# A change to a kernel

A Trainium2 kernel in raw Bass. Each change is traced through the code before it is run; then its result is given, and at the end why.

## The inputs

From the reference program:

~~~python
D_MODEL = 1024
BATCH = 1
SEQ = 256
DEPTH = 2
N_MIXERS = 2
N_POOL_LAYERS = (DEPTH + 1) // 2
N_DN_LAYERS = DEPTH // 2
RMS_EPS = 1e-6
POOL_WINDOWS = (2, 4, 8, 16)
POOL_GROUPS = len(POOL_WINDOWS)
POOL_GROUP_DIM = D_MODEL // POOL_GROUPS
DN_HEAD_DIM = 128
DN_HEADS = D_MODEL // DN_HEAD_DIM
DN_KEY_DIM = DN_HEADS * DN_HEAD_DIM
DN_CONV = 4
DN_CHUNK = 64
DN_IN_DIM = 4 * DN_KEY_DIM + 2 * DN_HEADS
DENSE_FF = 2816
N_EXPERTS = 8
TOP_K = 2
EXPERT_FF = 3584
DEPTH_2 = 1
MEM_LEN = 256
HD = 64
SB_HEADS = 8
FOX_HEADS = 8
MEM_HEADS = 4
MEM_HD = 128
D_SB = SB_HEADS * HD
D_FOX = FOX_HEADS * HD
D_MEM = MEM_HEADS * MEM_HD
N_BRANCH = 3
D_FF = 4 * D_MODEL
BLOCK_Q = 128
EPS = 1e-6
NEG_INF = -1e30
SPLITS = (D_SB, D_SB, D_SB, D_FOX, D_FOX, D_FOX, FOX_HEADS, D_MEM, N_BRANCH * D_MODEL)
D_IN = sum(SPLITS)
_drawn_inputs = setup_inputs
def setup_inputs(seed=0):
    out = dict(first_inputs(seed))
    for name, value in second_inputs(seed + 1).items():
        if name != "x":
            out[name + "_2"] = value
    return out
def setup_inputs(seed=0):
    import zlib
    import numpy as np
    out = dict(_drawn_inputs(seed))
    spreads = {}
    factors = {'g_mix_norm_2': 5.423,
     'g_mem_norm_2': 8.0,
     'g_fox_q_2': 8.0,
     'g_fox_k_2': 8.0,
     'g_mem_q_2': 8.0,
     'g_mem_k_2': 8.0,
     'g_mlp_norm_2': 9.36}
    for name, (base, spread) in spreads.items():
        noise = np.random.default_rng([zlib.crc32(name.encode()), seed]).standard_normal(out[name].shape)
        drawn = base * np.exp(spread * noise) if base else spread * noise
        out[name] = __import__('jax').numpy.asarray(drawn.astype(out[name].dtype))
    for name, factor in factors.items():
        out[name] = (out[name] * factor).astype(out[name].dtype)
    return out
~~~

## The kernel

This version passes the check below. Parts that the changes do not touch are left out, as marked.

~~~python
from contextlib import ExitStack
import numpy as np
import concourse.bass as bass
from concourse import mybir
F32 = mybir.dt.float32
FR = mybir.dt.float32r
I32 = mybir.dt.int32
ALU = mybir.AluOpType
ACT = mybir.ActivationFunctionType
AX = mybir.AxisListType.X
P = 128
D = 1024
S = 256
NT = S // P
KD = D // P
CB = 512
KC = 4
EPS = 1e-6
# ... lines 19 to 82 left out
    def block(name, w, c0, n, rows, k0=0, first_sizes=()):
# ... lines 84 to 101 left out
    for hf, (f0, blocks) in enumerate(FF_HALVES):
# ... lines 103 to 129 left out
    for hf in range(2):
# ... lines 131 to 139 left out
def build(nc, t, out):
    with ExitStack() as ctx:
        def sb(name, shape, dt=F32):
            return ctx.enter_context(nc.sbuf_tensor(name, shape, dt))
        def sem(name):
            return ctx.enter_context(nc.semaphore(name))
# ... lines 146 to 158 left out
        small = sb("small", [P, 336])
# ... lines 160 to 163 left out
        def at(name, shape, off, dt=F32):
            return nc.alloc_sbuf_tensor_at(name, shape, dt, offset=area + int(off * 1024))
        hid1 = at("hid1", [P, 16, S], 0, FR)
        hid2 = at("hid2", [P, 16, S], 16, FR)
# ... lines 168 to 203 left out
        mem_sq = at("mem_sq", [P, D], 0)
        h_sq = at("h_sq", [P, D], 16)
# ... lines 206 to 223 left out
        hs = small[:, 144:208].rearrange("p (a b) -> p a b", a=4)
        st = small[:, 208:272].rearrange("p (a b) -> p a b", a=16)
        dnv = small[:, 80:336].rearrange("p (a b) -> p a b", a=16)
        (V_BETA, V_X, V_M, V_E, V_G, V_GC, V_GL, V_EGC, V_EKD, V_SS, _, V_R, _, V_TMP, _, V_EA) = range(16)
# ... lines 228 to 236 left out
        NORMS = ("n0", "n1", "n2", "n3", "mm", "fin", "m2", "m3")
        def cells(tag, j):
            c = 8 * NORMS.index(tag) + 2 * j
            return small[:, c:c + 2]
# ... lines 241 to 245 left out
        for _, _, _, kc, n in pieces:
            stream.append((t["tiles"][_at:_at + P * kc * n].rearrange("(p x) -> p x", p=P), kc, n))
            _at += P * kc * n
        HEADED = {"mk": (k_memT, 128, "mem_k"), "sbq": (q_sbT, 0, None), "sbk": (k_sbT, 0, None),
                  "fxq": (q_foxT, 64, "fox_q"), "fxk": (k_foxT, 64, "fox_k"), "mq": (q_memT, 128, "mem_q")}
        KEPT = {"mv": v_mem, "sbv": v_sb, "fxv": v_fox}
        NORMED = [n for n in ("mk", "fxq", "fxk", "mq")]
# ... lines 253 to 256 left out
        WIDTH = {"sb": SB_HD, "fx": SB_HD, "mm": MEM_HD}
        QUERY_TILES = {"fx": (slice(0, P), slice(P, 3 * P)), "mm": (slice(0, S), slice(S, 2 * S))}
        O_OF = {"sb": o_sb, "fx": o_fox, "mm": o_mem}
# ... lines 260 to 273 left out
        tp_free = {"A": sem("tp_free_act"), "D": sem("tp_free_dve")}
        acc_free = {"A": sem("acc_free_act"), "D": sem("acc_free_dve")}
# ... lines 276 to 288 stand in the diff
        route_act = sem("route_act")
        route_dve = sem("route_dve")
        items_ready = sem("items_ready")
# ... lines 292 to 304 left out
        moe_done = sem("moe_done")
        mem_loaded = sem("mem_loaded")
# ... lines 307 to 312 stand in the diff
        sb_l = sem("sb_l")
        sb_sp = sem("sb_sp")
# ... lines 315 to 321 left out
        small_act = sem("small_act")
        small_dve = sem("small_dve")
# ... lines 324 to 331 left out
        rs_ready = sem("rs_ready")
        block = ctx.enter_context(nc.Block())
# ... lines 334 to 344 left out
        def _(pe):
# ... lines 346 to 353 left out
            def result(name):
                _, _, owner, n = batch_of[name]
                pe.wait_ge(tp_free[owner], n)
# ... lines 357 to 363 left out
            def tile(name, j, a1, a2, turned=None, ready=None, mid=None):
                banks, n, tiles = group_of[name][0], cbs[name][2], tiles_of[name]
                i, kc = tiles[j], stream[tiles[j]][1]
                k0 = sum(stream[q][1] for q in tiles[:j])
                assert i == len(tiles_done)
                tiles_done.append(i)
                s = i % SPL
                pe.wait_ge(split_hi, i + 1)
                if turned:
                    result((turned, (k0 + kc - 1) // 2))
                if ready:
                    ready(k0 + kc - 1)
                for tt in range(NT):
                    for k in range(kc):
                        ch = k0 + k
                        b1 = w_hi[:, s, k * n:k * n + n]
                        o = banks[tt][:, 0:n]
                        x1 = a1[:, ch, tt * P:tt * P + P]
                        x2 = a2[:, ch, tt * P:tt * P + P]
                        nc.tensor.matmul(o, x1, b1, start=j == 0 and k == 0, stop=False)
                        nc.tensor.matmul(o, x2, b1, start=False, stop=False)
                    if mid and tt == 0:
                        mid()
                pe.wait_ge(split_lo, i + 1)
                for tt in range(NT):
                    for k in range(kc):
                        b2 = w_lo[:, s, k * n:k * n + n]
                        x1 = a1[:, k0 + k, tt * P:tt * P + P]
                        last = nc.tensor.matmul(banks[tt][:, 0:n], x1, b2, start=False,
                                                stop=j == len(tiles) - 1 and k == kc - 1)
                last.then_inc(used, 1)
# ... lines 395 to 453 left out
            def deltanet():
# ... lines 455 to 474 left out
                for c in range(1, 8):
# ... lines 476 to 486 left out
                    if c == 2:
                        pe.wait_ge(small_dve, 2)
# ... lines 489 to 498 left out
                    if c == 7:
                        pe.wait_ge(rs_ready, 1)
# ... lines 501 to 593 left out
                nc.tensor.matmul(b[:, 0:8], C("before"), sel[0], start=True, stop=True)
                nc.tensor.matmul(b[:, 8:16], C("ones"), sel[0], start=True, stop=False)
                nc.tensor.matmul(b[:, 8:16], C("before"), sel[1], start=False, stop=True)
# ... lines 597 to 701 left out
            def second_block():
                def turn_heads(name):
                    if HEADED[name][1]:
                        pe.wait_ge(h_scaled, NORMED.index(name) + 1)
# ... lines 706 to 807 left out
                for br, (o, done) in enumerate(((o_sb, ("out", HEADS2.index(("sb", 7)))), (o_fox, ("out", HEADS2.index(("fx", 7)))),
                                                 (o_mem, ("out", HEADS2.index(("mm", 3)))))):
                    result(done)
                    for j in range(2):
                        b = tp_bank(("oT", br, j), "D")
                        for k in range(2):
                            for tt in range(NT):
                                ch = 2 * j + k
# ... lines 816 to 833 left out
                tile(out1, 1, xT1, xT2, mid=lambda: turn_norm("m3", h, (0,), (acc_free["D"], added(out0))))
                for hf in range(2):
                    def turn(b):
                        pe.wait_ge(relu_sq, 2 * (4 * hf + b + 1))
                        for tt in range(NT):
                            bk = tp_bank((("fhid", hf, b), tt), "D")
# ... lines 840 to 842 left out
                    if hf == 0:
                        up0, up1 = ("f_up", 0, 0), ("f_up", 0, 1)
                        begin(up0, "A")
                        tile(up0, 0, xT1, xT2, turned="m3")
                        turn_norm("m3", h, (1,), (acc_free["D"], 0, added(out1)))
                        begin(up1, "A")
                        tile(up1, 0, xT1, xT2)
                        tile(up0, 1, xT1, xT2, turned="m3")
                        tile(up1, 1, xT1, xT2)
                        turn(0)
                    for b in range(0 if hf else 2, 4):
# ... lines 854 to 866 stand in the diff
                for j in range(2):
                    ch = 2 * g + j
                    nc.tensor.matmul(b[:, j * S:j * S + S], pool_u[:, 0, ch * P:ch * P + P], pool_m[:, 0, g, :],
                                     start=True, stop=False)
                    last = nc.tensor.matmul(b[:, j * S + P:j * S + S], pool_u[:, 1, ch * P:ch * P + P],
                                            pool_m[:, 1, g, P:S], start=False, stop=True)
                last.then_inc(tp_done, 1)
            def pool_out(c):
# ... lines 875 to 880 left out
                result(("pool", 2 * c + 1))
                s = i % SPL
                for tt in range(NT):
                    for w in range(2):
                        for k in range(2):
                            ch = 4 * c + 2 * w + k
# ... lines 887 to 894 left out
            gemm(("pool_in", 0), "A", xT1, xT2, ready=lambda ch: pe.wait_ge(x_split, ch + 1))
# ... lines 896 to 910 left out
            tile(gate0, 0, xT1, xT2, turned="n1")
# ... lines 912 to 914 left out
            tile(gate0, 1, xT1, xT2, turned="n1")
            tile(up0, 1, xT1, xT2)
            for hf, (f0, blocks) in enumerate(FF_HALVES):
# ... lines 918 to 926 left out
                down0, down1 = ("down", hf, 0), ("down", hf, 1)
# ... lines 928 to 941 left out
        def _(sp):
            def load(tiles):
                for i in tiles:
# ... lines 945 to 947 left out
                    sp.dma_start(raw[:, i % RAW, 0:kc * n], src).then_inc(landed[i % RAW], 16)
# ... lines 949 to 961 left out
            sp.dma_start(row[:], t["rows"].broadcast_to((P, N_ROW))).then_inc(setup, 16)
# ... lines 963 to 972 left out
            sp.wait_ge(items_ready, 1)
            last = sp.value_load(item_i[0:1, 13:14], min_val=NE - 1, max_val=MAX_ITEMS - 1)
            def load_item(i, end):
                now = sp.value_load(item_i[0:1, bass.ds(i, 1)], min_val=0, max_val=NE - 1)
                after = sp.value_load(item_i[0:1, bass.ds(i + 1, 1)], min_val=0, max_val=NE - 1)
                for j in range(RAW, end):
# ... lines 979 to 981 left out
                    sp.wait_ge(items_ready, 1)
# ... lines 983 to 994 left out
        def _(act):
            act.wait_ge(first_in, 16)
            told = {}
            state = {"split": 0, "limit": NA, "own": 0, "hi": 0}
            def tell(ins, signal):
                told[signal] = told.get(signal, 0) + 1
                ins.then_inc(signal, 1)
                act.wait_ge(signal, told[signal])
            def own(ins):
                tell(ins, a_own)
            def split_to(n):
                n = min(n, state["limit"])
                for i in range(state["split"], n):
                    _, kc, w = stream[i]
# ... lines 1009 to 1019 left out
            def batch(name):
                b, n, _, _ = batch_of[name]
# ... lines 1022 to 1025 left out
                act.wait_ge(acc_free["D"], group_of[name][3])
            def norm_squares(tag, src, squares_to=None):
# ... lines 1028 to 1040 stand in the diff
                for p in [2 * half + q for half in halves for q in range(2)]:
                    b = batch((tag, p))
# ... lines 1043 to 1046 left out
                    for j in range(2):
                        tell(nc.scalar.activation(xT1[:, 2 * p + j, :], b[:, j * S:j * S + S], ACT.Copy,
                                                  scale=G(gain, step * (2 * p + j))), hi_out)
            def transition(tag, gain, end, complete):
                split_to(end + 1)
                norm_turn(tag, gain, halves=(0,))
                split_to(end + 3)
                complete()
# ... lines 1055 to 1061 stand in the diff
            def keep(name, dst):
                tell(nc.scalar.activation(dst, batch(name)[:, :].rearrange("p (a b) -> p a b", a=4), ACT.Copy),
                     tp_free["A"])
            def deltanet():
                def conv(c):
                    for j in range(2):
                        b = batch(("conv", c, j))
                        for k in range(2):
                            ch = 4 * c + 2 * j + k
                            tell(nc.scalar.activation(qkvT[ch // 8][:, ch % 8, :], b[:, k * S:k * S + S], ACT.Copy,
                                                      scale=G("conv", 4 * ch + 3)), hi_out)
                    for j in range(2):
                        result(("conv", c, j))
                        ch = 4 * c + 2 * j
                        x = qkvT[ch // 8][:, ch % 8:ch % 8 + 2, :]
                        tell(nc.scalar.activation(x, x, ACT.Silu), silu_done)
                for c in range(8):
                    banks = after(("dn_in", c))
                    if c < 6:
# ... lines 1081 to 1084 left out
                        norm_used("n2")
                        for tt in range(NT):
                            tell(nc.scalar.activation(xn[:, c % 2, tt * CB:tt * CB + CB], banks[tt][:, :], ACT.Copy,
                                                      scale=root("n2", tt)), acc_free["A"] if tt else a_own)
                    else:
                        for tt in range(NT):
                            tell(nc.scalar.activation(z_s[:, tt, (c - 6) * CB:(c - 5) * CB], banks[tt][:, :], ACT.Silu,
                                                      scale=root("n2", tt)), acc_free["A"] if tt else a_own)
                    if c == 1:
                        result("ba")
                        own(nc.scalar.activation(dnv[:, V_BETA, :], dnv[:, V_BETA, :], ACT.Exp, scale=-1.0))
                        own(nc.scalar.activation(dnv[:, V_EA, 0:8], R("alog"), ACT.Exp))
                        act.wait_ge(small_dve, 1)
                        own(nc.scalar.activation(dnv[:, V_E, :], dnv[:, V_E, :], ACT.Exp))
                        tell(nc.scalar.activation(dnv[:, V_E, :], dnv[:, V_E, :], ACT.Ln, bias=1.0), small_act)
                    if 1 <= c <= 6:
                        conv(c - 1)
                    if c == 4:
                        for m in range(2):
# ... lines 1104 to 1113 stand in the diff
                    for tt in range(NT):
                        for hg in range(2):
                            keep((n, tt, hg), dst[:, tt, 4 * hg:4 * hg + 4, :])
                for tt in range(NT):
                    for hg in range(2):
                        act.wait_ge(dec_min, 2 * tt + hg + 1)
                        x = buf["dec", tt, hg][:, :, :]
                        tell(nc.scalar.activation(x, x, ACT.Exp), dec_exp)
# ... lines 1122 to 1127 left out
                for tt in range(NT):
                    for hg in range(2):
                        keep(("vnew", tt, hg), buf["X", tt, hg][:, :, :])
                    if tt == 0:
                        for hg in range(2):
# ... lines 1133 to 1148 stand in the diff
                    b = batch(("gather", half))
                    tell(nc.scalar.activation(xT1[:, 4 * half:4 * half + 4, 0:P],
# ... lines 1151 to 1158 left out
                    split(j, 0)
                act.wait_ge(mem_loaded, 32)
# ... lines 1161 to 1169 stand in the diff
                    def split_until(j):
                        for k in range(at_[0], j):
# ... lines 1172 to 1206 left out
                act.wait_ge(moe_done, 1)
            def second_block():
# ... lines 1209 to 1215 stand in the diff
                    norm_used(norm)
                    if name in KEPT:
                        for tt in range(NT):
                            tell(nc.scalar.activation(KEPT[name][:, tt, :], banks[tt][:, :], ACT.Copy,
                                                      scale=root(norm, tt)), acc_free["A"] if tt else a_own)
                        return
                    x = xn[:, STAGE[name], :]
                    for tt in range(NT):
                        tell(nc.scalar.activation(x[:, tt * CB:tt * CB + CB], banks[tt][:, :], ACT.Copy,
                                                  scale=root(norm, tt)), acc_free["A"] if tt else a_own)
                    if name != "mk":
                        head_roots(name)
                def head_roots(name):
                    x = xn[:, STAGE[name], :]
                    if name in NORMED:
                        q = NORMED.index(name)
                        if q:
# ... lines 1233 to 1246 stand in the diff
                    if name in HEADED and prev[c % 2]:
                        split_to(group_of["b_in", name][1] + SPL - 1)
                        result(("heads", prev[c % 2], 1))
                    if name in HEADED:
                        prev[c % 2] = name
                    if c == 1:
                        split_to(group_of["b_in", name][1] + SPL - 1)
                        act.wait_ge(fox_dve, 1)
                        own(nc.scalar.activation(fx[:, F_E, :], fx[:, F_E, :], ACT.Exp))
                        tell(nc.scalar.activation(fx[:, F_E, :], fx[:, F_E, :], ACT.Ln, bias=1.0), fox_act)
                    headed(name)
                def scores(u):
                    kind, hh = HEADS2[u]
                    x = heads_in[:, u % 8, :]
                    if kind == "sb":
                        if u >= 8:
                            result(("out", u - 8))
# ... lines 1264 to 1300 left out
                for c in range(2):
                    for br in range(3):
# ... lines 1303 to 1307 left out
                        for tt in range(NT):
                            tell(nc.scalar.activation(gate2[:, tt, :], banks[tt][:, :], ACT.Sigmoid,
                                                      scale=root("m2", tt)), acc_free["A"] if tt else a_own)
# ... lines 1311 to 1318 left out
                for hf in range(2):
# ... lines 1320 to 1324 left out
                    for b in range(4):
# ... lines 1326 to 1328 left out
                        for tt in range(NT):
                            tell(nc.scalar.activation(gate_s[:, tt, :], banks[tt][:, :], ACT.Relu,
                                                      scale=root("m3", tt)), acc_free["A"] if tt else a_own)
# ... lines 1332 to 1336 left out
            def x_high(k):
                act.wait_ge(x_in[(k >= 2) + (k >= 4)], 16)
                nc.scalar.activation(xT1[:, k, :], x_T[:, k, :], ACT.Copy, scale=G("mix0", k)).then_inc(hi_out, 1)
                told[hi_out] = told.get(hi_out, 0) + 1
            for k in range(KD):
                x_high(k)
# ... lines 1343 to 1349 stand in the diff
                for tt in range(NT):
                    tell(nc.scalar.activation(pool_u[:, tt, c * CB:c * CB + CB], banks[tt][:, :], ACT.Copy,
                                              scale=root("n0", tt)), acc_free["A"] if tt else a_own)
# ... lines 1353 to 1356 left out
            transition("n1", "ffn0", group_of["pool_out", 1][1], lambda: act.wait_ge(h_done, 4))
            norm_used("n1")
# ... lines 1359 to 1361 left out
            for hf, (f0, blocks) in enumerate(FF_HALVES):
                nb = len(blocks)
                def hidden(b):
                    for tt in range(NT):
                        bk = batch((("hid", hf, b), tt))
                        n = cbs["up", hf, b][2] // P
                        tell(nc.scalar.activation(hid1[:, 4 * b:4 * b + n, tt * P:tt * P + P],
                                                  bk[:, 0:n * P].rearrange("p (k c) -> p k c", k=n), ACT.Copy), hi_out)
                for b in range(nb):
# ... lines 1371 to 1375 left out
                    for tt in range(NT):
                        tell(nc.scalar.activation(gate_s[:, tt, 0:n], banks[tt][:, 0:n], ACT.Silu, scale=root("n1", tt)),
# ... lines 1378 to 1382 left out
            transition("n2", "mix1", group_of["down", 1, 1][1],
                       lambda: act.wait_ge(acc_free["D"], group_of["down", 1, 1][3]))
# ... lines 1385 to 1390 stand in the diff
            told = {}
            state = {"split": 0, "limit": NA, "own": 0, "hi": 0, "sq": 0, "rs": 0, "acc": 0}
            def tell(ins, signal):
                told[signal] = told.get(signal, 0) + 1
                ins.then_inc(signal, 1)
                dve.wait_ge(signal, told[signal])
            def own(ins):
                tell(ins, d_own)
            def split_to(n):
                n = min(n, state["limit"])
                for i in range(state["split"], n):
                    _, kc, w = stream[i]
# ... lines 1403 to 1410 left out
                return banks
# ... lines 1412 to 1431 stand in the diff
                    if gain is None:
# ... lines 1433 to 1444 left out
            def transition(tag, gain, end, add):
                split_to(end + 1)
                norm_turn(tag, gain, halves=(0,))
# ... lines 1448 to 1457 stand in the diff
            def batch(name):
                b, n, owner, m = batch_of[name]
                assert owner == "D" and m == told.get(tp_free["D"], 0) + 1, name
                dve.wait_ge(tp_done, n)
                return b
            def narrow_batch(name, cols):
                n = cols.stop - cols.start
                tell(nc.vector.tensor_copy(narrow_T[0:n, :], batch((name, "T"))[0:n, 0:S]), tp_free["D"])
# ... lines 1466 to 1476 stand in the diff
                def conv(c):
                    for j in range(2):
                        b = batch(("conv", c, j))
                        high(2)
                        for back in range(1, CONV):
                            for k in range(2):
                                dve.wait_ge(d_own, told[d_own] - (back > 1))
                                ch = 4 * c + 2 * j + k
                                o = qkvT[ch // 8][:, ch % 8, back:S]
                                end = k == 1 and back == CONV - 1
                                nc.vector.scalar_tensor_tensor(
                                    out=o, in0=b[:, k * S:k * S + S - back], scalar=G("conv", 4 * ch + 3 - back),
                                    in1=o, op0=ALU.mult, op1=ALU.add).then_inc(tp_free["D"] if end else d_own, 1)
                                told[tp_free["D"] if end else d_own] += 1
                        dve.wait_ge(d_own, told[d_own])
                        dve.wait_ge(tp_free["D"], told[tp_free["D"]])
                state["limit"] = cbs["dn_in", 7][1]
                for c in range(8):
                    split_to(group_of["dn_in", c][1] + SPL - 1)
                    if c == 0:
# ... lines 1497 to 1500 left out
                        tell(nc.vector.tensor_tensor(wide(V_BETA), ba[:, :, 0, :], roots, ALU.mult), tp_free["D"])
# ... lines 1502 to 1505 left out
                        dve.wait_ge(small_act, 1)
# ... lines 1507 to 1509 left out
                        tell(nc.vector.scalar_tensor_tensor(out=wide(V_G), in0=wide(V_M), scalar=-1.0,
                                                            in1=dnv[:, V_EA, 0:8].unsqueeze(1).broadcast_to((P, NT, 8)),
                                                            op0=ALU.mult, op1=ALU.mult), small_dve)
                    if c == 6:
                        b = batch("ssq")
                        tell(nc.vector.tensor_scalar(dnv[:, V_SS:V_SS + 2, :].rearrange("p m (t h) -> p m t h", t=NT),
                                                     b[:, 0:32].rearrange("p (t m h) -> p m t h", t=NT, m=2),
                                                     EPS, None, ALU.add), tp_free["D"])
                        tell(nc.vector.memset(small[:, 70:71], 0.0), small_dve)
                    if 1 <= c <= 6:
                        conv(c - 1)
                    if c == 2:
                        b = batch("gc")
                        own(nc.vector.tensor_copy(dnv[:, V_GC:V_GC + 2, :], b[:, 0:32].rearrange("p (a b) -> p a b", a=2)))
                        tell(nc.vector.tensor_tensor(dnv[:, V_EKD, :], b[:, 16:32], dnv[:, V_GC, :], ALU.subtract),
                             tp_free["D"])
                        tell(nc.vector.memset(small[:, 70:71], 0.0), small_dve)
                    if c == 5:
# ... lines 1528 to 1544 stand in the diff
                    return m.unsqueeze(1).broadcast_to((P, 4, P))
                def level(l, tt, hg):
# ... lines 1547 to 1580 left out
                for tt in range(NT):
# ... lines 1582 to 1599 left out
                    for hg in range(2):
                        o = xn[:, tt, hg * CB:hg * CB + CB].rearrange("p (a b) -> p a b", a=4)
                        if tt:
                            tell(nc.vector.tensor_tensor(o, bank4(("o", tt, hg)), o, ALU.add), tp_free["D"])
                        else:
                            tell(nc.vector.tensor_copy(o, bank4(("o", tt, hg))), tp_free["D"])
                        tell(nc.vector.memset(small[:, 70:71], 0.0), o_done)
                state["limit"] = NA
# ... lines 1608 to 1615 stand in the diff
                        (P, HEADS, P)), ALU.mult), xn_done)
                split_to(cbs["dn_in", 7][1] + 1)
# ... lines 1618 to 1620 left out
            def experts():
                norm_turn("n3", "ffn1")
                dve.wait_ge(gain_in, 16)
# ... lines 1624 to 1630 stand in the diff
                     tp_free["D"])
                own(nc.vector.tensor_tensor(lg, lg, R("router_b").unsqueeze(1).broadcast_to((P, NT, NE)), ALU.add))
                jlt = C("jlt").rearrange("p (a b) -> p a b", a=NE)
                jlt2 = jlt.unsqueeze(1).broadcast_to((P, NT, NE, NE))
                big, tie = (rt[:, q:q + NT * NE, :].rearrange("p (t a) b -> p t a b", t=NT) for q in (R_BIG, R_TIE))
                other = lg.unsqueeze(2).broadcast_to((P, NT, NE, NE))
                this = lg.unsqueeze(3).broadcast_to((P, NT, NE, NE))
# ... lines 1638 to 1640 left out
                own(nc.vector.tensor_tensor(big, big, tie, ALU.add))
                own(nc.vector.tensor_reduce(rt[:, R_RANK:R_RANK + 2, :], big, AX, ALU.add))
# ... lines 1643 to 1645 left out
                tell(nc.vector.tensor_tensor(rt[:, R_EXP:R_EXP + 2, :], lg,
                                             rt[:, R_MAX, 0:2].unsqueeze(2).broadcast_to((P, NT, NE)), ALU.subtract),
# ... lines 1648 to 1688 left out
                for q, table in ((R_BIG, item_pos), (R_TIE, item_gate)):
                    x = rt[:, q:q + NT * more, :].rearrange("p (t r) e -> p t r e", t=NT)
                    own(nc.vector.tensor_tensor(x, table[:, :, 0:NE].unsqueeze(2).broadcast_to((P, NT, more, NE)),
                                                ind.unsqueeze(1).broadcast_to((P, NT, more, NE)), ALU.mult))
                    own(nc.vector.tensor_reduce(table[:, :, NE:NE + more], x, AX, ALU.add))
                own(nc.vector.tensor_scalar(item_pos[:, :, NE:NE + more], item_pos[:, :, NE:NE + more], float(P), None,
# ... lines 1695 to 1705 left out
                def split(j, i):
                    dve.wait_ge(m_hi, i * MT + (j + 1))
                    nc.vector.tensor_tensor(w_lo[:, j % SPL, :], raw[:, j % RAW, :], w_hi[:, j % SPL, :],
# ... lines 1709 to 1715 stand in the diff
                    reads = [0]
                    def split_until(j):
# ... lines 1718 to 1720 left out
                    def read(ins):
                        reads[0] += 1
                        ins.then_inc(m_read, 1)
# ... lines 1724 to 1735 left out
                    for f in range(FB):
# ... lines 1737 to 1748 left out
                        if f == FB - 2:
                            picks = [0]
                            def done(ins):
                                picks[0] += 1
                                ins.then_inc(m_pick, 1)
# ... lines 1754 to 1767 left out
                for tt in range(NT):
                    dve.wait_ge(m_tp, n * M_BANKS + (tt + 1))
                    hh = h[:, tt, CB:D]
                    ins = nc.vector.tensor_tensor(hh, tp[tt][:, :], hh, ALU.add)
                    if tt:
                        tell(ins, moe_done)
                    else:
                        own(ins)
            def second_block():
# ... lines 1777 to 1783 stand in the diff
                def headed(name):
                    dst, size, gain = HEADED[name]
                    if size:
                        q = NORMED.index(name)
                        n = NT * CB // size
                        dve.wait_ge(h_square, 2 * (q + 1))
                        own(nc.vector.tensor_reduce(hs[:, 0, 0:n], head_sq[:, :, :].rearrange(
                            "p t (a b) -> p (t a) b", b=size), AX, ALU.add))
# ... lines 1792 to 1800 stand in the diff
                def turned(name):
                    dst, size, gain = HEADED[name]
                    for j in range(2):
                        b = batch(("heads", name, j))[:, :].rearrange("p (a b) -> p a b", a=2)
                        o = dst[:, 2 * j:2 * j + 2, :]
                        tell(nc.vector.tensor_scalar(o, b, G(gain), None, ALU.mult) if size
# ... lines 1807 to 1813 stand in the diff
                    split_to(group_of["b_in", name][1] + SPL - 1)
                    if c == 2:
                        b = batch("cumf")
                        tell(nc.vector.tensor_copy(fx[:, F_CUM, :], b[:, 0:16]), tp_free["D"])
                    if c == 0:
                        turned("mk")
                    elif B_IN[c - 1][0] in HEADED:
                        turned(B_IN[c - 1][0])
                    if c == 1:
                        wide = lambda v: fx[:, v, :].rearrange("p (t h) -> p t h", t=NT)
                        b = narrow_batch("forget", FORGET)
                        tell(nc.vector.tensor_tensor(wide(F_NLF), b[:, 0:16].rearrange("p (t h) -> p t h", t=NT),
                                                     cells("m2", 2).unsqueeze(2).broadcast_to((P, NT, 8)), ALU.mult),
                             tp_free["D"])
                        own(nc.vector.tensor_tensor(wide(F_NLF), wide(F_NLF),
                                                    R("forget").unsqueeze(1).broadcast_to((P, NT, 8)), ALU.add))
# ... lines 1830 to 1852 left out
                        tell(nc.vector.tensor_copy(x[:, 0:2 * S], b[:, :]), tp_free["D"])
# ... lines 1854 to 1927 left out
                for hf in range(2):
# ... lines 1929 to 1946 left out
                    for c in range(2):
                        add_to_h(("f_down", hf, c), c)
                        if hf:
                            tell(nc.vector.memset(small[:, 70:71], 0.0), out_done)
            def add_to_h(name, c):
                banks = after(name)
                for tt in range(NT):
                    hh = h[:, tt, c * CB:c * CB + CB]
                    tell(nc.vector.tensor_tensor(hh, banks[tt][:, :], hh, ALU.add), acc_free["D"] if tt else d_own)
# ... lines 1956 to 1960 left out
            for k in range(KD):
# ... lines 1962 to 1968 stand in the diff
                tell(nc.vector.tensor_tensor(mix2[:, 2 * g:2 * g + 2, :], b[:, :].rearrange("p (a b) -> p a b", a=2),
                                             mix1[:, 2 * g:2 * g + 2, :].bitcast(F32), ALU.subtract), tp_free["D"])
            def pool_add(c):
                banks, end = group_of["pool_out", c][:2]
                dve.wait_ge(used, end)
                for tt in range(NT):
                    tell(nc.vector.tensor_tensor(pool_t[:, tt, :], banks[tt][:, :], R("scale")[:, c * CB:c * CB + CB],
                                                 ALU.mult), acc_free["D"] if tt else d_own)
                for tt in range(NT):
                    hh = h[:, tt, c * CB:c * CB + CB]
                    tell(nc.vector.tensor_tensor(hh, hh, pool_t[:, tt, :], ALU.add), h_done)
# ... lines 1980 to 2065 left out
~~~

## The check

Each version is built for the chip and then run in the instruction-level simulator with its race detector on. The run must end, and the outputs must be finite and agree with the reference within bounds. A version can fail by a data race, a semaphore race, a deadlock, NaN or inf, wrong values, a read of memory that it has not written, or a refusal by the build. The simulator fills memory that was never written with NaN and refuses most reads of bytes that still belong to an earlier tile.

## Change 1, to the kernel above

~~~diff
--- before.py
+++ after.py
@@ -276,13 +276,11 @@
         a_own = sem("a_own")
         d_own = sem("d_own")
         sq_done = sem("sq_done")
-        rs_done = sem("rs_done")
         xn_done = sem("xn_done")
         norm_ready = sem("norm_ready")
         hi_out = sem("hi_out")
         out_done = sem("out_done")
         out_sent = sem("out_sent")
-        v_done = sem("v_done")
         h_done = sem("h_done")
         silu_done = sem("silu_done")
         gain_in = sem("gain_in")
@@ -307,6 +305,7 @@
         h_square = sem("h_square")
         h_sq_v = sem("h_sq_v")
         h_rs = sem("h_rs")
+        p_own = sem("p_own")
         h_scaled = sem("h_scaled")
         fox_dve = sem("fox_dve")
         fox_act = sem("fox_act")
@@ -854,13 +853,12 @@
                         gemm(("f_up", hf, b), "A", xT1, xT2)
                         if b:
                             turn(b - 1)
-                    result((("fhid", hf, 2), 1))
                     down0 = ("f_down", hf, 0)
                     begin(down0, "D")
                     for j in range(4):
                         if j == 2:
                             turn(3)
-                        tile(down0, j, hid1, hid2, ready=(lambda ch: result((("fhid", hf, 3), 1))) if j == 3 else None)
+                        tile(down0, j, hid1, hid2, ready=lambda ch: result((("fhid", hf, ch // 4), 1)))
                     gemm(("f_down", hf, 1), "D", hid1, hid2)
             def mix(g):
                 b = tp_bank(("pool", g), "D")
@@ -1028,13 +1026,6 @@
                 for tt in range(NT):
                     tell(nc.scalar.activation(xn[:, tt, :] if squares_to is None else squares_to, src[:, tt, :], ACT.Square,
                                               accum_out=cells(tag, 0)[:, tt:tt + 1]), sq_done)
-            def norm_power(tag):
-                act.wait_ge(v_done, NORMS.index(tag) + 1)
-                own(nc.scalar.activation(cells(tag, 2), cells(tag, 1), ACT.Ln))
-                tell(nc.scalar.activation(cells(tag, 2), cells(tag, 2), ACT.Exp, scale=-0.5), rs_done)
-            def norm_root(tag, src, squares_to=None):
-                norm_squares(tag, src, squares_to)
-                norm_power(tag)
             def norm_used(tag):
                 act.wait_ge(norm_ready, NORMS.index(tag) + 1)
             def norm_turn(tag, gain, step=1, halves=(0, 1)):
@@ -1055,7 +1046,6 @@
                 norm_squares(tag, h)
                 norm_turn(tag, gain, halves=(1,))
                 split_to(end + 4)
-                norm_power(tag)
             def result(name):
                 _, _, owner, n = batch_of[name]
                 act.wait_ge(tp_free[owner], n)
@@ -1104,10 +1094,7 @@
                             tell(nc.scalar.activation(squares[:, 8 * m:8 * m + 8, :], qkvT[m][:, :, :], ACT.Square),
                                  o_squared)
                     if c == 6:
-                        act.wait_ge(small_dve, 4)
-                        own(nc.scalar.activation(dnv[:, V_R:V_R + 2, :], dnv[:, V_SS:V_SS + 2, :], ACT.Ln))
-                        tell(nc.scalar.activation(dnv[:, V_R:V_R + 2, :], dnv[:, V_R:V_R + 2, :], ACT.Exp, scale=-0.5),
-                             small_act)
+                        act.wait_ge(small_dve, 3)
                         own(nc.scalar.activation(dnv[:, V_EGC, :], dnv[:, V_GC, :], ACT.Exp))
                         tell(nc.scalar.activation(dnv[:, V_EKD, :], dnv[:, V_EKD, :], ACT.Exp), small_act)
                 for n, dst in (("vn", vn), ("kn", kn)):
@@ -1133,16 +1120,13 @@
                             keep(("state", 0, hg), memory_s[:, 4 * hg:4 * hg + 4, :])
                     act.wait_ge(o_done, 2 * tt + 2)
                     tell(nc.scalar.activation(o_sq[tt][:, :], xn[:, tt, :], ACT.Square), o_squared)
-                act.wait_ge(small_dve, 5)
-                own(nc.scalar.activation(dnv[:, V_R, :], dnv[:, V_SS, :], ACT.Ln))
-                tell(nc.scalar.activation(dnv[:, V_R, :], dnv[:, V_R, :], ACT.Exp, scale=-0.5), small_act)
                 norm_turn("o", "dn_norm", 0)
             def experts():
                 act.dma_start(R("scale"), t["rows2"].broadcast_to((P, D))).then_inc(gain_in, 16)
                 split_to(group_of[("dn_out", 1)][1] + SPL)
                 norm_turn("n3", "ffn1")
                 whole(("dn_out", 1))
-                norm_root("n3", h, mem_sq[:, :])
+                norm_squares("n3", h, mem_sq[:, :])
                 act.wait_ge(route_dve, 2)
                 tell(nc.scalar.activation(rt[:, R_EXP:R_EXP + 2, :], rt[:, R_EXP:R_EXP + 2, :], ACT.Exp), route_act)
                 for half in range(2):
@@ -1161,9 +1145,6 @@
                 for tt in range(NT):
                     tell(nc.scalar.activation(mem_sq[:, :].rearrange("p (k c) -> p k c", k=KD), mem_in[tt], ACT.Square,
                                               accum_out=cells("mm", 0)[:, tt:tt + 1]), sq_done)
-                act.wait_ge(v_done, NORMS.index("mm") + 1)
-                own(nc.scalar.activation(cells("mm", 2), cells("mm", 1), ACT.Ln))
-                tell(nc.scalar.activation(cells("mm", 2), cells("mm", 2), ACT.Exp, scale=-0.5), rs_done)
                 n = n_items(act)
                 with act.Fori(0, n) as i:
                     at_ = [SPL]
@@ -1209,7 +1190,7 @@
                 state["limit"] = len(stream)
                 norm_turn("mm", "mem2")
                 split_to(NA + SPL)
-                norm_root("fin", h)
+                norm_squares("fin", h)
                 def headed(name):
                     banks = after(("b_in", name))
                     norm = "mm" if name in ("mk", "mv") else "m2"
@@ -1233,14 +1214,10 @@
                             act.wait_ge(h_sq_v, q)
                         for tt in range(NT):
                             tell(nc.scalar.activation(head_sq[:, tt, :], x[:, tt * CB:tt * CB + CB], ACT.Square), h_square)
-                        act.wait_ge(h_sq_v, q + 1)
-                        n = NT * CB // HEADED[name][1]
-                        own(nc.scalar.activation(hs[:, 1, 0:n], hs[:, 0, 0:n], ACT.Ln))
-                        tell(nc.scalar.activation(hs[:, 1, 0:n], hs[:, 1, 0:n], ACT.Exp, scale=-0.5), h_rs)
                 headed("mk")
                 headed("mv")
                 norm_turn("m2", "mix2")
-                norm_root("m2", h, h_sq[:, :])
+                norm_squares("m2", h, h_sq[:, :])
                 head_roots("mk")
                 prev = {0: None, 1: "mk"}
                 for c, (name, _) in enumerate(B_IN):
@@ -1343,7 +1320,7 @@
                 split_to({0: 1, 1: 2, 3: 3, 7: 4}.get(k, 0))
             split_to(cbs["pool_in", 1][1])
             act.wait_ge(h_in, 16)
-            norm_root("n0", h)
+            norm_squares("n0", h)
             norm_used("n0")
             for c in range(2):
                 banks = after(("pool_in", c))
@@ -1385,6 +1362,49 @@
             deltanet()
             experts()
             second_block()
+        @block.gpsimd
+        def _(pool):
+            told = {}
+            def tell(ins, signal):
+                told[signal] = told.get(signal, 0) + 1
+                ins.then_inc(signal, 1)
+                pool.wait_ge(signal, told[signal])
+            def own(ins):
+                tell(ins, p_own)
+            def like(v):
+                x = small[:, 72:73]
+                return x.broadcast_to(v.shape) if len(v.shape) == 2 else x.unsqueeze(1).broadcast_to(v.shape)
+            def inverse_root(y, v, u):
+                own(nc.gpsimd.tensor_tensor(y, v, like(v), ALU.pow))
+                own(nc.gpsimd.tensor_tensor(u, y, y, ALU.mult))
+                own(nc.gpsimd.tensor_tensor(u, u, v, ALU.mult))
+                own(nc.gpsimd.tensor_scalar(u, u, -0.5, 1.5, ALU.mult, ALU.add))
+                return nc.gpsimd.tensor_tensor(y, y, u, ALU.mult)
+            def norm_root(tag):
+                ss, v, y, u = (cells(tag, j) for j in range(4))
+                pool.wait_ge(sq_done, 2 * (NORMS.index(tag) + 1))
+                own(nc.gpsimd.tensor_scalar(v, ss, 1.0 / D, EPS, ALU.mult, ALU.add))
+                tell(inverse_root(y, v, u), norm_ready)
+            own(nc.gpsimd.memset(small[:, 72:73], -0.5))
+            for tag in ("n0", "n1", "n2"):
+                norm_root(tag)
+            pool.wait_ge(small_dve, 4)
+            own(inverse_root(dnv[:, V_R:V_R + 2, :], dnv[:, V_SS:V_SS + 2, :], dnv[:, V_TMP:V_TMP + 2, :]))
+            tell(nc.gpsimd.tensor_scalar(dnv[:, V_R, :], dnv[:, V_R, :], float(P) ** -0.5, None, ALU.mult), rs_ready)
+            pool.wait_ge(small_dve, 5)
+            tell(inverse_root(dnv[:, V_R, :], dnv[:, V_SS, :], dnv[:, V_TMP, :]), rs_ready)
+            for tag in ("n3", "mm", "fin", "m2"):
+                norm_root(tag)
+            for q, name in enumerate(NORMED):
+                n = NT * CB // HEADED[name][1]
+                pool.wait_ge(h_sq_v, q + 1)
+                y = hs[:, 1, 0:n]
+                if name in ("fxq", "mq"):
+                    own(inverse_root(y, hs[:, 0, 0:n], hs[:, 2, 0:n]))
+                    tell(nc.gpsimd.tensor_scalar(y, y, float(HEADED[name][1]) ** -0.5, None, ALU.mult), h_rs)
+                else:
+                    tell(inverse_root(y, hs[:, 0, 0:n], hs[:, 2, 0:n]), h_rs)
+            norm_root("m3")
         @block.vector
         def _(dve):
             dve.wait_ge(first_in, 16)
@@ -1412,20 +1432,8 @@
             def high(n=1):
                 state["hi"] += n
                 dve.wait_ge(hi_out, state["hi"])
-            def norm_value(tag):
-                k = NORMS.index(tag) + 1
-                dve.wait_ge(sq_done, 2 * k)
-                tell(nc.vector.tensor_scalar(cells(tag, 1), cells(tag, 0), 1.0 / D, EPS, ALU.mult, ALU.add), v_done)
-            def norm_newton(tag):
-                v, y, u = (cells(tag, j) for j in range(1, 4))
-                dve.wait_ge(rs_done, NORMS.index(tag) + 1)
-                own(nc.vector.tensor_tensor(u, y, y, ALU.mult))
-                own(nc.vector.tensor_tensor(u, u, v, ALU.mult))
-                own(nc.vector.tensor_scalar(u, u, -0.5, 1.5, ALU.mult, ALU.add))
-                tell(nc.vector.tensor_tensor(y, y, u, ALU.mult), norm_ready)
-            def norm_root(tag):
-                norm_value(tag)
-                norm_newton(tag)
+            def norm_used(tag):
+                dve.wait_ge(norm_ready, NORMS.index(tag) + 1)
             def norm_turn(tag, gain, step=1, halves=(0, 1)):
                 for p in [2 * half + q for half in halves for q in range(2)]:
                     b = batch_of[tag, p][0]
@@ -1448,10 +1456,9 @@
                 split_to(end + 2)
                 add()
                 split_to(end + 3)
-                norm_value(tag)
                 norm_turn(tag, gain, halves=(1,))
                 split_to(end + 4)
-                norm_newton(tag)
+                norm_used(tag)
             def result(name):
                 _, _, owner, n = batch_of[name]
                 dve.wait_ge(tp_free[owner], n)
@@ -1466,11 +1473,6 @@
                 return batch(name)
             def bank4(name):
                 return batch(name)[:, :].rearrange("p (a b) -> p a b", a=4)
-            def newton(y, v, u):
-                own(nc.vector.tensor_tensor(u, y, y, ALU.mult))
-                own(nc.vector.tensor_tensor(u, u, v, ALU.mult))
-                own(nc.vector.tensor_scalar(u, u, -0.5, 1.5, ALU.mult, ALU.add))
-                own(nc.vector.tensor_tensor(y, y, u, ALU.mult))
             def deltanet():
                 def wide(v):
                     return dnv[:, v, :].rearrange("p (t h) -> p t h", t=NT)
@@ -1528,17 +1530,13 @@
                         tell(nc.vector.tensor_copy(narrow_T[0:2 * HEADS, :], batch("ssqT")[0:2 * HEADS, 0:S]),
                              tp_free["D"])
                     if c == 7:
-                        dve.wait_ge(small_act, 2)
-                        newton(dnv[:, V_R:V_R + 2, :], dnv[:, V_SS:V_SS + 2, :], dnv[:, V_TMP:V_TMP + 2, :])
-                        tell(nc.vector.tensor_scalar(dnv[:, V_R, :], dnv[:, V_R, :], float(P) ** -0.5, None, ALU.mult),
-                             rs_ready)
                         for m in range(2):
                             for p in range(4):
                                 b = batch(("unit", m, p))
                                 x = qkvT[m][:, 2 * p:2 * p + 2, :]
                                 tell(nc.vector.tensor_tensor(x, b[:, :].rearrange("p (a b) -> p a b", a=2), x, ALU.mult),
                                      tp_free["D"])
-                dve.wait_ge(small_act, 3)
+                dve.wait_ge(small_act, 2)
                 def by_token(v, tt, hg):
                     return dnv[:, v, tt * 8 + 4 * hg:tt * 8 + 4 * hg + 4].unsqueeze(2).broadcast_to((P, 4, P))
                 def by_head(m):
@@ -1608,8 +1606,7 @@
                 head_sums(1)
                 tell(nc.vector.tensor_scalar(dnv[:, V_SS, :], dnv[:, V_SS, :], 1.0 / P, EPS, ALU.mult, ALU.add), small_dve)
                 own(nc.vector.tensor_tensor(xn[:, 1, :], xn[:, 1, :], z_s[:, 1, :], ALU.mult))
-                dve.wait_ge(small_act, 4)
-                newton(dnv[:, V_R, :], dnv[:, V_SS, :], dnv[:, V_TMP, :])
+                dve.wait_ge(rs_ready, 2)
                 for tt in range(NT):
                     o = xn[:, tt, :].rearrange("p (a b) -> p a b", a=HEADS)
                     tell(nc.vector.tensor_tensor(o, o, dnv[:, V_R, 8 * tt:8 * tt + 8].unsqueeze(2).broadcast_to(
@@ -1624,7 +1621,7 @@
                 for tt in range(NT):
                     tell(nc.vector.tensor_tensor(xn[:, tt, :], h[:, tt, :], R("scale"), ALU.mult), xn_done)
                 b = narrow_batch("router", ROUTER)
-                norm_root("n3")
+                norm_used("n3")
                 lg = rt[:, R_LG:R_LG + 2, :]
                 tell(nc.vector.tensor_tensor(lg, b[:, 0:16].rearrange("p (a b) -> p a b", a=2),
                                              cells("n3", 2).unsqueeze(2).broadcast_to((P, NT, NE)), ALU.mult),
@@ -1709,7 +1706,7 @@
                                             ALU.subtract).then_inc(m_lo, 1)
                 for j in range(SPL):
                     split(j, 0)
-                norm_root("mm")
+                norm_used("mm")
                 n = n_items(dve)
                 with dve.Fori(0, n) as i:
                     at_ = [SPL]
@@ -1777,7 +1774,7 @@
                 state["limit"] = len(stream)
                 norm_turn("mm", "mem2")
                 split_to(NA + SPL)
-                norm_root("fin")
+                norm_used("fin")
                 for tt in range(NT):
                     tell(nc.vector.scalar_tensor_tensor(out=h[:, tt, :], in0=h[:, tt, :], scalar=root("fin", tt),
                                                         in1=R("final"), op0=ALU.mult, op1=ALU.mult), h_done)
@@ -1792,9 +1789,6 @@
                         tell(nc.vector.tensor_scalar(hs[:, 0, 0:n], hs[:, 0, 0:n], 1.0 / size, EPS, ALU.mult, ALU.add),
                              h_sq_v)
                         dve.wait_ge(h_rs, q + 1)
-                        newton(hs[:, 1, 0:n], hs[:, 0, 0:n], hs[:, 2, 0:n])
-                        if name in ("fxq", "mq"):
-                            own(nc.vector.tensor_scalar(hs[:, 1, 0:n], hs[:, 1, 0:n], float(size) ** -0.5, None, ALU.mult))
                         x = xn[:, STAGE[name], :].rearrange("p (a b) -> p a b", b=size)
                         tell(nc.vector.tensor_tensor(x, x, hs[:, 1, 0:n].unsqueeze(2).broadcast_to((P, n, size)),
                                                      ALU.mult), h_scaled)
@@ -1807,7 +1801,7 @@
                              else nc.vector.tensor_copy(o, b), tp_free["D"])
                 split_to(group_of["b_in", "mv"][1] + SPL - 1)
                 norm_turn("m2", "mix2")
-                norm_root("m2")
+                norm_used("m2")
                 headed("mk")
                 state["limit"] = cbs["b_in", B_IN[-1][0]][1]
                 for c, (name, _) in enumerate(B_IN):
@@ -1962,7 +1956,7 @@
                 x_low(k)
                 split_to({0: 1, 1: 2, 3: 3, 7: 4}.get(k, 0))
             split_to(cbs["pool_in", 1][1])
-            norm_root("n0")
+            norm_used("n0")
             def mix_low(g):
                 b = batch_of["pool", g][0]
                 high()
~~~

### Trace

1. Hunks in order.
- Semaphores `rs_done` and `v_done` go, `p_own` comes.
- PE: the wait on `("fhid", hf, 2)` goes; every `down0` tile waits on `("fhid", hf, ch // 4)`.
- ACT: `norm_power` and `norm_root` go, with the Ln/Exp pairs on `cells`, `V_R` and `hs[:, 1]`; a `small_dve` wait becomes 3.
- New GpSimd block: a constant in `small[:, 72:73]`, and `inverse_root` by `ALU.pow` plus one Newton step for norms, DeltaNet roots and head roots.
- DVE: `norm_value`, `norm_newton` and `newton` go; `norm_used` comes; `small_act` 3 becomes 2; `rs_ready` 2 replaces `small_act` 4; the `mm` and `fin` sites wait `norm_ready`.

2. PE tiles. Does any tile start before its hidden block exists? `tile` calls `ready(k0 + kc - 1)`. With `hid1` at 16 chunks and four tiles of `KC = 4`, ch is 3, 7, 11, 15, giving blocks 0, 1, 2, 3. Blocks 0 to 2 are turned before `down0`; `turn(3)` is issued at j = 2, before tile 3 asks for block 3. Waits are inclusive on `tp_free["D"]`, so tile 2 still waits for block 2. The lambda is called inside the same iteration. The second `f_down` follows all four waits. Closed.

3. `norm_ready` counts. GpSimd goes n0, n1, n2, then n3, mm, fin, m2, then m3: values 1 to 8, equal to `NORMS.index(tag) + 1`. It waits `sq_done` at 2, 4, 6, 8, 10, 12, 14, 16. ACT writes two squares per tag in the same order: n0, the n1 and n2 transitions, n3, mm, fin, m2. The m3 site is in omitted lines; PE turns m3 by halves, consistent with the retained `transition`. Only GpSimd now increments `norm_ready`.

4. Who writes the operands? `cells(tag, 0)` comes from `accum_out`, and both accumulations precede the `sq_done` pair. v, y and u are columns 8k+2 to 8k+7, each written by GpSimd before it is read. The constant is column 72, written and waited through `own` before n0. The eight tags end at column 63, the DVE dummy memsets hit 70, and `dnv` starts at 80. Among the printed views nothing overlaps column 72; an alias in omitted lines would not show.

5. Shapes and legality. For cells and heads v is `[P, 2]` or `[P, n]`, and `[P, 1]` broadcasts. For `dnv[:, V_SS:V_SS + 2, :]` v is `(P, 2, 16)`, and `unsqueeze(1)` gives `(P, 1, 1)`. All operands are fp32 SBUF, so the ban on GpSimd in PSUM is not touched. The Trainium skill does not say whether GpSimd takes `pow`; this remains a residual risk. Values are a mean or a sum of squares plus EPS, positive, so the power is finite, and `y*(1.5 - 0.5*v*y*y)` keeps the earlier Newton step.

6. Pool ordering. The Trainium skill's GPSIMD reference warns that consecutive Pool instructions are no barrier between cores. Here every intermediate goes through `own`, which waits `p_own`, and the final product is told or owned before anything reads it. For `rs_ready` 1 the product is owned before the scale by `P ** -0.5`. Closed by `pool.wait_ge(signal, told[signal])`.

7. `small_dve`. The increments are 1 at c = 0 (omitted, but ACT waits for 1 and PE's wait at c = 2 is for 2), 2 for `V_G`, 3 for the gc memset, 4 for ssq and 5 for the output sums. ACT at c = 6 now needs only `V_GC` and `V_EKD`, both complete before 3. The roots wait 4, after `V_SS` was told through `tp_free["D"]`.

8. `small_act`. It now has two increments: Ln at c = 1, and `V_EKD` Exp at c = 6. DVE waits 1 and then 2; `V_EGC` is owned before the second. No wait for 3 or 4 is printed any longer.

9. DeltaNet root buffers across engines. Could DVE overwrite `V_SS` while GpSimd reads it? DVE at c = 7 waits the `unit` batches, which PE issues after `pe.wait_ge(rs_ready, 1)`, and that follows GpSimd's reads. `head_sums` comes later. In reverse, GpSimd's second write of `V_R` waits `small_dve` 5, after DVE consumed PE's unit results, so PE's reads of the first roots are past. `V_TMP` is rows 13 and 14, clear of `V_EA` at 15. The first use of row 12 (`V_R+1`) lies between `V_R` and `V_TMP`. DVE's last multiply waits `rs_ready` 2. Ordered.

10. Deadlock around c = 6 and 7: PE waits `rs_ready` 1, GpSimd waits `small_dve` 4, which DVE posts before `conv(5)` from a batch PE issues without `rs_ready`. No cycle appears.

11. Removed DVE waits on `sq_done`. Did they guard a rewrite of h or xn? In `transition`, DVE formerly waited squares before `norm_turn` half 1; that turn makes the transposed low part, not h. The closing `norm_used` reaches past `sq_done` through GpSimd. For fin, `norm_used("fin")` precedes the rewrite of h. For mm it precedes the `Fori`. These close transitively.

12. Heads. For q = 0 (mk), q = 1 (fxq), q = 3 (mq): ACT posts `h_square`, DVE writes `hs[:, 0]` and tells `h_sq_v` q+1, GpSimd writes rows 2 and 1 and tells `h_rs` q+1, DVE multiplies and tells `h_scaled`. n is 8 for size 128 and 16 for 64, within the 16 columns. GpSimd's next write of row 1 follows DVE's next `h_sq_v`, which follows that multiply. DVE's next `hs[:, 0]` follows `h_rs`. ACT no longer waits `h_sq_v` q+1, but keeps `act.wait_ge(h_sq_v, q)` before reusing `head_sq`; staging is kept by `result(("heads", prev[c % 2], 1))`. The factor for fxq and mq moved unchanged.

13. Counters on DVE: `conv` reads `told[d_own]` directly. `pool_add` has already told `d_own`, so the key exists, and the relative counts stay right after fewer `own` calls.

14. Weighing. No certain fault was met. The riskiest access is GpSimd's rewrite of `V_R` and its read of `V_SS` beside DVE and PE; `rs_ready` 1 ahead of the unit batches and `small_dve` 5 close it. What is left is acceptance of `pow` on GpSimd and an unseen user of column 72. A pass is the forecast.

Verdict before the run: it passes the check (chance of passing: 82 in 100).

### Result

The version failed with a data race.

~~~text
RaceCondition: Single-core race (core 0)
READ(item_i_104) without proper synchronization with prior op WRITE(item_i_104) which is DVE instruction #413, but this READ is only synchronized with DVE instructions through #394.
Prior Instruction I-10372 : DVE TensorCopy wait:S[d_own]>=136 out=[dt.int32@item_i_104_set:[[16, 128], [1, 16]]] in=[dt.float32@item_f_103_set:[[16, 128], [1, 16]]]  update:S[items_ready]++1
Current Instruction I-8099 : ACT TensorLoad wait:S[sq_done]>=10 out=[R[Activation_tmp_load_item_i_104_8098]] in=[dt.int32@item_i_104_set+12:[[16, 1], [1, 1]]] 
~~~

## Trying a fix

ACT's `TensorLoad` of `item_i` at offset 12, likely the load in `n_items(act)`, has only `sq_done` >= 10 before it. That is the second `mm` square, ACT's own work. The writer is DVE #413, whose cast posts `items_ready`; ACT is ordered with DVE only through #394. Before the change, ACT waited `v_done` at 5, which DVE posted in `norm_value("mm")`, after the cast and the first splits. The deleted line `act.wait_ge(v_done, NORMS.index("mm") + 1)` carried that order; GpSimd now takes `sq_done` directly. The repair must order the cast before ACT's load. `items_ready` at 1 is the producer's own signal, which SP already uses. DVE's `n_items(dve)` lost its own `v_done` wait likewise, so it gets the same guard.

~~~diff
--- before.py
+++ after.py
@@ -1146,4 +1146,5 @@
                     tell(nc.scalar.activation(mem_sq[:, :].rearrange("p (k c) -> p k c", k=KD), mem_in[tt], ACT.Square,
                                               accum_out=cells("mm", 0)[:, tt:tt + 1]), sq_done)
+                act.wait_ge(items_ready, 1)
                 n = n_items(act)
                 with act.Fori(0, n) as i:
@@ -1708,4 +1709,5 @@
                     split(j, 0)
                 norm_used("mm")
+                dve.wait_ge(items_ready, 1)
                 n = n_items(dve)
                 with dve.Fori(0, n) as i:
~~~

The new waits put DVE #413 before both loads. They add no increment and no storage. They should not deadlock: DVE reached the cast before posting the old `v_done` 5, at which ACT waited in the same place. The remaining risk is another use in the left-out loop lines that leaned on the removed `v_done` or `rs_done` waits, such as a buffer or slot reused after the first splits, or the untried `pow` values. A pass is more likely than not. Chance of passing: 77 in 100.

The patched version passed the check.

The patched version passed, so ACT's wait on `items_ready` cures the race; the patched version was not run on a chip. It keeps the whole of change 1. The wait before `n_items(dve)` was not tested alone: the message names ACT's load only, and the cast is DVE's own instruction, so the run does not show that DVE needed the guard. Whether the cast already waits for itself stands in left-out lines. The body of `n_items` and the line of the cast are left out too. That the load belongs to `n_items(act)` is borne out by the message's `sq_done` wait and by the place of the wait that cured it; that the cast came before the old `v_done` 5 is inferred from the pass of the version before change 1.

## Why change 1 failed

A wait that feeds one calculation also orders its signaller's earlier compute, when the increment it waits for sits on a compute instruction. That is what protected the load before change 1: `act.wait_ge(v_done, NORMS.index("mm") + 1)` guarded the values of "mm", and by its place it covered `item_i` too. The Trainium skill's architecture page gives the rule: engines run in parallel and synchronize only through semaphores. A chip can be harmed too: ACT could read an old count and run its `Fori` a wrong number of times (not run).

The trace in hindsight. Step 11 went wrong by its scope. It asked which buffers the removed DVE waits guarded, and closed "mm" with "it precedes the `Fori`", which speaks of DVE's `norm_used("mm")`. ACT's removed wait on `v_done` was never traced, and step 1 folded it into "the Ln/Exp pairs" without listing it as a wait. The silent assumption was that it served only `cells("mm", 1)`.

The printed hunk shows `n = n_items(act)` directly below the deleted lines. SP guards its own value loads of `item_i` with `sp.wait_ge(items_ready, 1)`, and no such wait is printed on ACT before its call. Asking what else `v_done` ordered would have exposed the gap.

The printed counts in steps 3, 7, 8 and 12 hold on recount. Step 14's ranking, which put the `V_R` rewrite first, and its claim that only `pow` and column 72 were left open fall with step 11. The risks named in steps 4 and 5, column 72 and `pow` on GpSimd, did not fail the check in the patched version.

To carry over. When arithmetic moves to another engine and a cross-engine wait is deleted with it, list every later access on the waiting engine, writes as well as reads, register loads and loop counts included, and those on engines that were ordered through it. Find for each what still orders it after the earlier access to the same bytes that the wait used to cover.
